# Two transformer blocks with sink attention, differential attention and expert layers

A Trainium2 kernel in Tile, and a series of changes to it. Each change is traced through the code, then its result is given.

The kernel runs 256 tokens through two blocks: attention with a sink, a gated feed-forward, then differential attention beside a gated unit, followed by expert layers that pick the top 16 candidates. Most matmul weights arrive by DMA into `raw` tiles and are split into a high and a low part, and `mm3`, `gemm_n` and `tile_mm` sum three matmuls per split weight slice in the eight `mm` banks of PSUM. The work between matmuls is interleaved by hand: `todo` holds closures that `do_next` runs between weight tiles, `pending` holds the `ada` generators that `pump` advances, and `st` passes tiles between the attention stages. Semaphores and slots are generated from the tile accesses, and a slot is released only after every access to its tile. The `ab` groups fill `qT`, `kT`, `vA`, `gu` and `gv`, `gate_steps` and `d_out` fill the `cat` operands, and `gemm_n` multiplies those in `AB_OUT_ORDER`.

## The inputs

The reference program's inputs, by name, type and shape:

~~~text
x: float32 [1, 256, 1024]
c: float32 [1, 1024]
rel_bias: float32 [32, 16]
att_w_qkv: float32 [1, 1024, 1536]
att_w_o: float32 [1, 1024, 1024]
att_sink: float32 [1, 16]
ret_w_in: float32 [0, 1024, 6144]
ret_w_o: float32 [0, 2048, 1024]
ret_decay_fwd: float32 [0, 4]
ret_decay_bwd: float32 [0, 4]
ada_w: float32 [1, 1024, 6144]
ada_b: float32 [1, 6144]
mix_norm_pre: float32 [1, 1024]
mix_norm_post: float32 [1, 1024]
ffn_norm_pre: float32 [1, 1024]
ffn_norm_post: float32 [1, 1024]
ffn_w_in: float32 [1, 1024, 5632]
ffn_w_out: float32 [1, 2816, 1024]
c_2: float32 [1, 1024]
ctx_2: float32 [1, 256, 1024]
c_ctx_2: float32 [1024]
ada_w_2: float32 [2, 1024, 6144]
ada_b_2: float32 [2, 6144]
ln_g_2: float32 [2, 2, 1024]
ln_b_2: float32 [2, 2, 1024]
ab_w_in_2: float32 [1, 1024, 4096]
ab_w_out_2: float32 [1, 1536, 1024]
diff_lam_2: float32 [1, 4, 64]
diff_norm_g_2: float32 [1, 128]
sgu_ln_g_2: float32 [1, 512]
sgu_ln_b_2: float32 [1, 512]
sgu_w_2: float32 [1, 4, 128, 128]
sgu_b_2: float32 [1, 4, 128]
pool_w_in_2: float32 [1, 1024, 1024]
pool_w_grp_2: float32 [1, 4, 256, 256]
pool_scale_2: float32 [1, 1024]
pool_w_out_2: float32 [1, 1024, 1024]
peer_wq_2: float32 [2, 1024, 2048]
peer_keys_2: float32 [2, 8, 2, 128, 128]
peer_u_2: float32 [2, 16384, 1024]
peer_v_2: float32 [2, 16384, 1024]
~~~

## The kernel

This version passes the check below. Parts that the changes do not touch are left out, as marked.

~~~python
import math
from contextlib import ExitStack
import numpy as np
import concourse.bass as bass
import concourse.tile as tile
from concourse import mybir
from concourse._compat import with_exitstack
F32 = mybir.dt.float32
F32R = mybir.dt.float32r
F16 = mybir.dt.float16
I32 = mybir.dt.int32
U32 = mybir.dt.uint32
AF = mybir.ActivationFunctionType
OP = mybir.AluOpType
AX = mybir.AxisListType.X
P = 128
D = 1024
KD = 8
NTOK = 256
FFT = 22
EPS = 1e-6
LN_EPS = 1e-5
ALPHA = 4.0 ** 0.25
LAM_INIT = 0.8 - 0.6 * math.exp(-0.3 * 0)
NEG = -3.0e38
GSC = 16384.0
PAIRS = [(a, 16 // (a + 1)) for a in range(16)]
NCAND = sum(n for _, n in PAIRS)
C_MPRE, C_MPOST, C_FPRE, C_FPOST = 0, 8, 16, 24
C_AB1, C_AB2 = 32, 80
C_LNG, C_LNB = 176, 208
C_DNG, C_SGUB, C_PSC = 240, 241, 245
NCOLS = 253
K_ID, K_REV, K_COS, K_SIN, K_CAND = 0, 128, 256, 384, 512
NK = 512 + 64
LOOK = 2
class _Weights:
    def __init__(self, plan, load, split):
        self.plan, self.load, self.split = plan, load, split
        self.raw, self.parts = {}, {}
        self.loaded = self.done = self.used = 0
    def load_to(self, n):
        while self.loaded < min(n, len(self.plan)):
            self.raw[self.loaded] = self.load(self.plan[self.loaded][1])
            self.loaded += 1
# ... lines 46 to 53 left out
    def ahead(self, n):
        self.split_to(self.used + n)
    def use(self, key, look=LOOK):
        assert self.plan[self.used][0] == key, (self.plan[self.used][0], key)
        self.split_to(self.used + 1 + look)
        w = self.parts.pop(self.used)
        self.used += 1
        return w
# ... lines 62 to 76 left out
        def u(a, b):
            return [(("u", li, e), t["u"][li, e], None) for e in range(a, b)]
        def v(a, b, raw=()):
            return [(("v", li, e), t["v"][li, e], "raw" if e in raw else None) for e in range(a, b)]
        p += u(0, 112) + v(0, 16) + u(112, 128) + v(16, 64, V_RAW) + v(64, 128)
    return p
AB_ORDER = (2, 0, 6, 7, 3, 4, 1, 5)
AB_OUT_ORDER = (8, 9, 10, 11, 0, 1, 2, 3, 4, 5, 6, 7)
V_RAW = tuple(range(18, 60, 4))
@with_exitstack
def tile_two_blocks(ctx: ExitStack, tc: tile.TileContext, t: dict, taps=None):
# ... lines 88 to 90 left out
    const = ctx.enter_context(tc.tile_pool(name="const", bufs=1))
    p_t4 = ctx.enter_context(tc.tile_pool(name="t4", bufs=4))
    p_raw = ctx.enter_context(tc.tile_pool(name="raw", bufs=5))
    p_hi = ctx.enter_context(tc.tile_pool(name="hi", bufs=3))
    p_lo = ctx.enter_context(tc.tile_pool(name="lo", bufs=3))
    p_h = ctx.enter_context(tc.tile_pool(name="hT", bufs=1))
    p_big = ctx.enter_context(tc.tile_pool(name="big", bufs=7))
    p_s1 = ctx.enter_context(tc.tile_pool(name="s1", bufs=5))
    p_sm = ctx.enter_context(tc.tile_pool(name="sm", bufs=16))
    p_c8 = ctx.enter_context(tc.tile_pool(name="c8", bufs=6))
    p_pk = ctx.enter_context(tc.tile_pool(name="pk", bufs=1))
    ps_mm = ctx.enter_context(tc.tile_pool(name="mm", bufs=8, space=bass.MemoryType.PSUM))
    p_dr = ctx.enter_context(tc.tile_pool(name="dr", bufs=1, space=bass.MemoryType.DRAM))
# ... lines 104 to 106 left out
    def tap(name, src, view=None):
        if name in taps:
            dma(out=taps[name] if view is None else view(taps[name]), in_=src)
    def tap_acc(name, acc):
        if name in taps:
            for i in range(4):
                y = s1(512)
                vec.tensor_copy(out=y, in_=acc[i])
                tap(name, y, lambda a, i=i: a[i // 2 * P:i // 2 * P + P, i % 2 * 512:i % 2 * 512 + 512])
    def mm(shape):
        n = int(np.prod(shape[1:]))
        v = ps_mm.tile([P, 512], F32, tag="mm", name="mm")[:, 0:n]
        return v.rearrange("p (a b) -> p a b", b=shape[2]) if len(shape) == 3 else v
    def t4(n=1024, dt=F32):
        b = p_t4.tile([P, 1024], F32, tag="t4", name="t4")
        return (b if dt == F32 else b.bitcast(dt))[:, 0:n]
    def s1(n=256, dt=F32):
        return p_s1.tile([P, 512], dt, tag="s1", name="s1")[:, 0:n]
    def sm(n):
        return p_sm.tile([P, 16], F32, tag="sm", name="sm")[:, 0:n]
    def c8():
        return p_c8.tile([P, 8], F32, tag="c8", name="c8")
    def big(dt=F32):
        return p_big.tile([P, 4096], dt, tag="big", name="big")
    def big_T(dt, n=16):
        b = big(dt).rearrange("p (k n) -> p k n", n=NTOK)
        return [b[:, i * n:(i + 1) * n, :] for i in range(16 // n)]
    def hT_tiles():
        return (p_h.tile([P, KD, NTOK], F32R, tag="hTh", name="hTh"),
                p_h.tile([P, KD, NTOK], F32R, tag="hTl", name="hTl"))
    def chunks_of(x):
        return [x[:, i // 2, (i % 2) * 512:(i % 2) * 512 + 512] for i in range(4)]
    def load(src):
        r = p_raw.tile([P, 1024], F32, tag="raw", name="raw")
        dma(out=r, in_=src)
        return r
    def hilo(src, hi, lo, eng=None):
        act.activation(out=hi, in_=src, func=AF.Copy)
        (eng or vec).tensor_tensor(out=lo, in0=src, in1=hi.bitcast(F32), op=OP.subtract)
    def split(r, eng):
        hi = p_hi.tile([P, 1024], F32R, tag="hi", name="hi")
        lo = p_lo.tile([P, 1024], F32R, tag="lo", name="lo")
        hilo(r, hi, lo, pool if eng == "pool" else vec)
        return hi, lo
    W = _Weights(_plan(t), load, split)
    def mm3(out, parts):
        n = len(parts)
        for i, (sh, sl, mh, ml) in enumerate(parts):
            pe.matmul(out, lhsT=sh, rhs=mh, start=(i == 0), stop=False)
            pe.matmul(out, lhsT=sh, rhs=ml, start=False, stop=False)
            pe.matmul(out, lhsT=sl, rhs=mh, start=False, stop=(i == n - 1))
    def gemm_t(out, w, hT):
        wh, wl = [x.rearrange("p (k c) -> p k c", c=P) for x in w]
        mm3(out, [(wh[:, k, :], wl[:, k, :], hT[0][:, k, :], hT[1][:, k, :]) for k in range(KD)])
    def gemm_n(acc, sT, w, first, last, halves=(0, 1)):
        (sh, sl), (wh, wl) = sT, w
        cs = [slice(c * 512, c * 512 + 512) for c in range(2)]
        for hf in halves:
            o = acc[hf * 2:hf * 2 + 2]
            tk = slice(hf * P, hf * P + P)
            for c in range(2):
                pe.matmul(o[c], lhsT=sh[:, tk], rhs=wh[:, cs[c]], start=first, stop=last and wl is None)
            if wl is None:
                continue
            for c in range(2):
                pe.matmul(o[c], lhsT=sh[:, tk], rhs=wl[:, cs[c]], start=False, stop=False)
            for c in range(2):
                pe.matmul(o[c], lhsT=sl[:, tk], rhs=wh[:, cs[c]], start=False, stop=last)
    TAIL = 2
    def gemm_rows(acc, sTs, keys, first=True, pumps=0):
        n = len(sTs)
        for k in range(n - TAIL):
            gemm_n(acc, sTs[k], W.use(keys[k]), first and k == 0, False)
            pump(pumps)
        return [(sTs[k], W.use(keys[k], n - k)) for k in range(n - TAIL, n)]
    def gemm_tail(acc, tail, hf):
        for i, (sT, w) in enumerate(tail):
            gemm_n(acc, sT, w, False, i == len(tail) - 1, (hf,))
    fill_q = []
    credit = [0.0]
    def fill(budget):
        credit[0] = min(credit[0] + budget, 3.0) if fill_q else 0.0
        while fill_q and credit[0] > 0:
            c, f = fill_q.pop(0)
            f()
            credit[0] -= c
    def fill_all():
        while fill_q:
            fill_q.pop(0)[1]()
    pending = []
    def pump(n):
        while n > 0 and pending:
            try:
                next(pending[0])
                n -= 1
            except StopIteration:
                pending.pop(0)
    def drain():
        pump(10 ** 6)
    mods = [const.tile([P, 48], F32, name=f"mod{i}") for i in range(4)]
    def ada(w, row, mod, bcol, chunks, group=8, loaded=None):
        chunks = list(chunks)
        nxt = None if loaded else load(w[chunks[0]])
        for i, j in enumerate(chunks):
            if loaded:
                r = loaded[i]
            else:
                r = nxt
                if i + 1 < len(chunks):
                    nxt = load(w[chunks[i + 1]])
            vec.scalar_tensor_tensor(out=r, in0=r, scalar=1.0, in1=row, op0=OP.mult, op1=OP.mult,
                                     accum_out=mod[:, j:j + 1])
            if j % group == group - 1:
                s = slice(j - group + 1, j + 1)
                vec.tensor_tensor(out=mod[:, s], in0=mod[:, s], in1=cols[:, bcol + s.start:bcol + s.stop], op=OP.add)
            yield
    def silu_row(row):
        act.activation(out=row, in_=row, func=AF.Silu)
        return row
    def row_of(col8):
        out = t4()
        for q in range(2):
            b = mm([P, 4, P])
            for i in range(4):
                pe.matmul(b[:, i, :], lhsT=col8[:, q * 4 + i:q * 4 + i + 1].to_broadcast([P, P]), rhs=ident,
                          start=True, stop=True)
            act.activation(out=out[:, q * 512:q * 512 + 512], in_=b.rearrange("p a b -> p (a b)"), func=AF.Copy)
        return out
    def row_dma(src):
        r = t4()
        dma(out=r, in_=src.partition_broadcast(P))
        return r
    def cmul(a, b):
        o = c8()
        vec.tensor_tensor(out=o, in0=a, in1=b, op=OP.mult)
        return o
# ... lines 243 to 254 left out
    def T_banks(qs=range(4)):
        return {q: mm([P, 2, NTOK]) for q in qs}
    def T_half(bs, src, hf):
        for q, b in bs.items():
            for i in range(2):
                dc = q * 2 + i
                pe.transpose(b[:, i, hf * P:hf * P + P], src[:, hf, dc * P:dc * P + P], ident)
    def T_out(bs, sc, sh, dst, tapname=None, on_vec=(1, 3)):
        for q, b in bs.items():
            f = s1(512).rearrange("p (a b) -> p a b", b=NTOK)
# ... lines 265 to 273 left out
            hilo(f, dst[0][:, q * 2:q * 2 + 2, :], dst[1][:, q * 2:q * 2 + 2, :])
    def rsqrt(out, var, eps, mul=1.0):
        n = out.shape[-1]
        v = sm(n)
        vec.tensor_scalar(out=v, in0=var, scalar1=mul, scalar2=eps, op0=OP.mult, op1=OP.add)
        pool.tensor_tensor(out=out, in0=v, in1=mhalf[:, 0:n], op=OP.pow)
    def rms_scale(chunks):
# ... lines 281 to 287 left out
        return r
    def rms_mul(src, dst, hf, r):
        c, d = [chunks_of(z)[hf * 2:hf * 2 + 2] for z in (src, dst)]
        act.activation(out=d[0], in_=c[0], func=AF.Copy, scale=r)
        vec.tensor_scalar(out=d[1], in0=c[1], scalar1=r, scalar2=None, op0=OP.mult)
    def rms_half(src, dst, hf):
        rms_mul(src, dst, hf, rms_scale(chunks_of(src)[hf * 2:hf * 2 + 2]))
    def rms_rows(acc, row, hf):
        r = rms_scale(acc[hf * 2:hf * 2 + 2])
        y = [s1(512) for _ in range(2)]
        for i in range(2):
            vec.tensor_tensor(out=y[i], in0=acc[hf * 2 + i], in1=row[:, i * 512:i * 512 + 512], op=OP.mult)
        return y, r
    def rms_residual(yr, X, hf):
        y, r = yr
        for i, x in enumerate(chunks_of(X)[hf * 2:hf * 2 + 2]):
            vec.scalar_tensor_tensor(out=x, in0=y[i], scalar=r, in1=x, op0=OP.mult, op1=OP.add)
    def ln_stats(src):
        n = src.shape[-1]
        k = n // 512
        st_ = p_c8.tile([P, 2, 6], F32, tag="st", name="st")
        for i in range(k):
            vec.bn_stats(out=st_[:, i, :], in_=src[:, i * 512:i * 512 + 512])
        mv = sm(2)
        vec.bn_aggr(out=mv, in_=st_[:, 0:k, :])
        r = sm(1)
        rsqrt(r, mv[:, 1:2], LN_EPS)
        return mv[:, 0:1], r
# ... lines 316 to 327 left out
    def affine(X, n, lgrow, lbrow, engines):
        for i, (xc, nn) in enumerate(zip(chunks_of(X), chunks_of(n))):
            s = slice((i % 2) * 512, (i % 2) * 512 + 512)
            e = engines[i]
            e.tensor_tensor(out=xc, in0=nn, in1=lgrow[:, s], op=OP.mult)
            e.tensor_tensor(out=xc, in0=xc, in1=lbrow[:, s], op=OP.add)
    cols = const.tile([P, NCOLS], F32, name="cols")
    kst = const.tile([P, NK], F32, name="kst")
    xn = big().rearrange("p (z s d) -> p z s d", z=2, s=2)
    X, N = xn[:, 0], xn[:, 1]
    xspill = p_dr.tile([NTOK, D], F32, name="xspill")
    crow = t4()
    dma(out=crow, in_=t["c"].partition_broadcast(P))
    mhalf = const.tile([P, 2], F32, name="mhalf")
# ... lines 342 to 349 left out
    def kv_load(k):
        dma(out=kvw[:, k * 1024:k * 1024 + 1024], in_=t["att_kv"][k])
# ... lines 352 to 367 left out
    rb = const.tile([32, 16], F32, name="rb")
    sink = const.tile([P, 16], F32, name="sink")
    oh = t4(512)
    msk = t4(512)
    btab = p_dr.tile([16, 512], F32, name="btab")
# ... lines 373 to 393 left out
    s1c = const.tile([P, 8], F32, name="s1c")
# ... lines 395 to 418 left out
    def q_tile(j):
        b = mm([P, NTOK])
        gemm_t(b, W.use(("q", j), 1), hT)
        act.activation(out=qT[:, j, :], in_=b, func=AF.Copy, scale=0.125)
# ... lines 423 to 433 left out
    act.activation(out=vR, in_=b, func=AF.Copy)
    pending.append(ada(t["ada1"], crow, mod1, C_AB1, range(16, 40)))
    oTh, oTl = big_T(F32R, 8)
    pT_all = big()
    pT_buf = [pT_all[:, 512 * i:512 * i + 512].rearrange("p (s q) -> p s q", q=NTOK) for i in range(8)]
    st = {}
    def a_scores(u):
        j, par = divmod(u, 2)
        kt, g = j // 4, j % 4
        head = (2 * kt + par) * 4 + g
# ... lines 444 to 446 left out
        for hf in range(2):
            pe.matmul(b[:, hf, :], lhsT=qT[pr, j, hf * P:hf * P + P], rhs=kT[pr, kt, :], start=True, stop=True)
        lg = s1(512).rearrange("p (s q) -> p s q", q=NTOK)
        for hf in range(2):
            vec.tensor_tensor(out=lg[:, hf, :], in0=b[:, hf, :],
                              in1=biases[head // 8][:, head % 8, P * hf:P * hf + NTOK], op=OP.add)
        m = sm(2)
        vec.tensor_reduce(out=m, in_=lg, axis=AX, op=OP.max)
# ... lines 455 to 457 left out
    def a_exp(u):
        lg, nm, sk = st.pop(("l", u))
        dn = sm(4)
        for hf in range(2):
            act.activation(out=lg[:, hf, :], in_=lg[:, hf, :], func=AF.Exp, bias=nm[:, hf:hf + 1],
                           accum_out=dn[:, hf:hf + 1])
        act.activation(out=dn[:, 2:4], in_=nm, func=AF.Exp, bias=sk)
        st["e", u] = lg, dn
    def a_norm(u):
        lg, dn = st.pop(("e", u))
        rc = sm(2)
        vec.tensor_tensor(out=rc, in0=dn[:, 0:2], in1=dn[:, 2:4], op=OP.add)
        vec.reciprocal(out=rc, in_=rc)
        vec.tensor_scalar(out=lg[:, 0, :], in0=lg[:, 0, :], scalar1=rc[:, 0:1], scalar2=None, op0=OP.mult)
        act.activation(out=lg[:, 1, :], in_=lg[:, 1, :], func=AF.Copy, scale=rc[:, 1:2])
        st["p", u] = lg
    def a_transpose(u):
        lg = st.pop(("p", u))
        b = mm([P, 2, NTOK])
        for s in range(2):
            for hf in range(2):
                pe.transpose(b[:, s, hf * P:hf * P + P], lg[:, hf, s * P:s * P + P], ident)
        pT = pT_buf[u % 8]
        act.activation(out=pT, in_=b, func=AF.Copy)
        st["t", u] = pT
    def a_values(u):
        j, par = divmod(u, 2)
        pT = st.pop(("t", u))
        if par == 0:
            st["o", j] = mm([P, NTOK])
# ... lines 488 to 492 left out
    def a_out(j):
        hilo(st.pop(("o", j)), oTh[:, j, :], oTl[:, j, :])
    acc_o = []
    def o_tile(k):
        if k == 0:
            acc_o.extend(mm([P, 512]) for _ in range(4))
        gemm_n(acc_o, (oTh[:, k, :], oTl[:, k, :]), W.use(("o", k)), k == 0, False)
    for u in range(16 + 5):
# ... lines 501 to 504 left out
        if u < 16:
            a_scores(u)
        if u >= 5 and u % 2 == 1 and (u - 5) // 2 < 8:
            a_out((u - 5) // 2)
        if u % 2:
# ... lines 510 to 514 left out
        if u < 16:
            a_exp(u)
        if u % 2 == 0 and u // 2 + 1 < 8:
            q_tile(u // 2 + 1)
        if u >= 16:
            o_tile(u - 16)
        pump(2 if u in (13, 17, 20) else 1)
    acc = acc_o
    prow = row_of(prow_c)
# ... lines 524 to 530 left out
    s2c, b2c = fold(mod1[:, 32:40], mod1[:, 24:32], cols[:, C_FPRE:C_FPRE + 8])
    yr.append(rms_rows(acc, prow, 1))
    r0 = rms_scale(chunks_of(X)[0:2])
    rms_residual(yr[1], X, 1)
# ... lines 535 to 540 left out
    W.ahead(2)
    tap("x1a", X, lambda a: a.rearrange("(s p) d -> p s d", p=P))
    hT = hT_tiles()
    T_out(bs, s2c, b2c, hT)
    cT = big_T(F32R, 8)
    CB = big()
# ... lines 547 to 553 left out
    mod2, mod3, modc = mods[1], mods[2], mods[3]
    pending.append(ada(t["ada2"][0], ccrow, modc, C_AB2, range(0, 16)))
    pending.append(ada(t["ada1"], crow, mod1, C_AB1, range(40, 48)))
    pending.append(ada(t["ada2"][0], crow2, mod2, C_AB2, range(0, 48)))
    uh, ul = big_T(F32R)[0], big_T(F32R)[0]
    uh2, ul2 = big_T(F32R, 8)
    uT = [(uh[:, j, :], ul[:, j, :]) if j < 16 else (uh2[:, j - 16, :], ul2[:, j - 16, :]) for j in range(FFT)]
    def ff_post(j, b):
        a = s1()
        act.activation(out=a, in_=b[:, 0, :], func=AF.Silu)
        u = s1()
        vec.tensor_tensor(out=u, in0=a, in1=b[:, 1, :], op=OP.mult)
        hilo(u, uT[j][0], uT[j][1])
    prev = None
    for j in range(FFT):
        b = mm([P, 2, NTOK])
        gemm_t(b[:, 0, :], W.use(("fi", j, 0)), hT)
        if j == 0:
            silu_row(ccrow)
            silu_row(crow2)
        if prev is not None:
            ff_post(*prev)
        pump(2 if j % 4 == 3 else 1)
        gemm_t(b[:, 1, :], W.use(("fi", j, 1)), hT)
        prev = (j, b)
# ... lines 579 to 587 left out
    for k in range(FFT - 4):
        gemm_n(acc, uT[k], W.use(("fo", k)), k == 0, False)
        pump(1 if k % 4 else 0)
    prow = row_of(cmul(mod1[:, 40:48], cols[:, C_FPOST:C_FPOST + 8]))
    tail = gemm_rows(acc, uT[-4:], [("fo", k) for k in range(FFT - 4, FFT)], False, 1)
# ... lines 593 to 603 left out
    W.ahead(2)
    tap("block1", X, lambda a: a.rearrange("(s p) d -> p s d", p=P))
    hT = hT_tiles()
    T_out(bs, sc, sh, hT, "ab_hx")
    QB = big()
    qT = QB[:, 0:2048].rearrange("p (h n) -> p h n", n=NTOK)
    gv = QB[:, 2048:3072].rearrange("p (s c) -> p s c", c=512)
    gu = QB[:, 3072:4096].rearrange("p (s c) -> p s c", c=512)
    kT = big().rearrange("p (h n) -> p h n", n=512)
    vA = big().rearrange("p (s c) -> p s c", c=D)
    lam = const.tile([P, 4], F32, name="lam")
    def rope(o, hf):
# ... lines 616 to 620 left out
        r3 = r.rearrange("p (g z f) -> p g z f", z=2, f=32)
        tb = s1(512).rearrange("p (z g f) -> p z g f", z=2, f=32)
        vec.tensor_tensor(out=tb[:, 0], in0=bb, in1=sn, op=OP.mult)
        vec.tensor_tensor(out=tb[:, 1], in0=a, in1=sn, op=OP.mult)
        vec.tensor_tensor(out=r3[:, :, 0, :], in0=a, in1=cs, op=OP.mult)
        vec.tensor_tensor(out=r3[:, :, 1, :], in0=bb, in1=cs, op=OP.mult)
        pool.tensor_tensor(out=r3[:, :, 0, :], in0=r3[:, :, 0, :], in1=tb[:, 0], op=OP.subtract)
        pool.tensor_tensor(out=r3[:, :, 1, :], in0=r3[:, :, 1, :], in1=tb[:, 1], op=OP.add)
        return r
    def nat_T(r, dst):
        b = mm([P, 4, P])
        for i in range(4):
            pe.transpose(b[:, i, :], r[:, i * P:i * P + P], ident)
        act.activation(out=dst, in_=b, func=AF.Copy)
    todo = []
    def do_next():
        if todo:
            todo.pop(0)()
    def ab_evac(gidx, o4):
        q4 = gidx % 2 * 4
        q5 = gidx % 2 * 512
        if gidx < 4:
            dst, off = (qT, 0) if gidx < 2 else (kT, 256)
            rs = {}
            def rot(hf):
                rs[hf] = rope(o4[hf], hf)
            def ctx_copy(hf):
                rs[2 + hf] = t4(512)
                act.activation(out=rs[2 + hf], in_=o4[2 + hf], func=AF.Copy)
            todo.append(lambda: rot(0))
            todo.append(lambda: rot(1))
            todo.append(lambda: nat_T(rs[0], dst[:, q4:q4 + 4, off:off + P]))
            todo.append(lambda: nat_T(rs[1], dst[:, q4:q4 + 4, off + P:off + 2 * P]))
            if gidx >= 2:
                todo.append(lambda: [ctx_copy(hf) for hf in range(2)])
                todo.append(lambda: [nat_T(rs[2 + hf], dst[:, q4:q4 + 4, hf * P:hf * P + P]) for hf in range(2)])
        elif gidx < 6:
            todo.insert(0, lambda: [act.activation(out=vA[:, (i + 2) % 4, q5:q5 + 512], in_=o4[i], func=AF.Copy)
                                 for i in range(4)])
        else:
            todo.append(lambda: [act.activation(out=(gu if gidx == 6 else gv)[:, hf, :], in_=o4[hf],
                                                func=AF.Gelu_apprx_tanh) for hf in range(2)])
    def ab_group(gidx, pumps=0):
        kvg = 2 <= gidx < 6
        if not kvg:
            do_next()
        o4 = [mm([P, 512]) for _ in range(4 if kvg else 2)]
        srcs = [(hT, 0, o4[0]), (hT, 1, o4[1])]
        if kvg:
            srcs = [(cT, 0, o4[2]), (cT, 1, o4[3])] + srcs
        def tile_mm(k2, w, srcs):
            wh, wl = w
            for (s, hf, o) in srcs:
                tk = slice(hf * P, hf * P + P)
                for kk in range(2):
                    k = k2 * 2 + kk
                    c = slice(kk * 512, kk * 512 + 512)
                    pe.matmul(o, lhsT=s[0][:, k, tk], rhs=wh[:, c], start=(k == 0), stop=False)
                    pe.matmul(o, lhsT=s[0][:, k, tk], rhs=wl[:, c], start=False, stop=False)
                    pe.matmul(o, lhsT=s[1][:, k, tk], rhs=wh[:, c], start=False, stop=(k == 7))
        for k2 in range(4):
            tile_mm(k2, W.use(("ab", gidx, k2)), srcs)
            for _ in range(len(srcs) // 2):
                do_next()
            pump(int((k2 + 1) * pumps) - int(k2 * pumps))
        ab_evac(gidx, o4)
    def lam_prep():
        lamv = t4(256)
        dma(out=lamv, in_=t["diff_lam"].partition_broadcast(P))
        for i in range(2):
            vec.scalar_tensor_tensor(out=s1(64), in0=lamv[:, i * 128:i * 128 + 64], scalar=1.0,
                                     in1=lamv[:, i * 128 + 64:i * 128 + 128], op0=OP.mult, op1=OP.mult,
                                     accum_out=lam[:, i:i + 1])
        act.activation(out=lam[:, 0:2], in_=lam[:, 0:2], func=AF.Exp)
        vec.tensor_tensor(out=lam[:, 2:3], in0=lam[:, 0:1], in1=lam[:, 1:2], op=OP.subtract)
        vec.tensor_scalar(out=lam[:, 3:4], in0=lam[:, 2:3], scalar1=LAM_INIT, scalar2=-1.0, op0=OP.add, op1=OP.mult)
    dng = const.tile([P, 1], F32, name="dng")
    vec.tensor_scalar(out=dng, in0=cols[:, C_DNG:C_DNG + 1], scalar1=1.0 - LAM_INIT, scalar2=None, op0=OP.mult)
    c1 = big_T(F32R)[0]
    cat = {}
    for i in range(4):
        cat[i] = (c1[:, i, :], c1[:, 8 + i, :])
        cat[8 + i] = (c1[:, 4 + i, :], c1[:, 12 + i, :])
    def gate_steps():
        sws = s1(512).rearrange("p (g c) -> p g c", c=P)
        dma(out=sws, in_=t["sgu_w"])
        ln = ccrow
        dma(out=ln, in_=t["sgu_ln"].partition_broadcast(P))
        yield
        for hf in range(2):
            mu, rs = ln_stats(gv[:, hf, :])
            vec.tensor_scalar(out=gv[:, hf, :], in0=gv[:, hf, :], scalar1=mu, scalar2=rs, op0=OP.subtract, op1=OP.mult)
            vec.tensor_tensor(out=gv[:, hf, :], in0=gv[:, hf, :], in1=ln[:, 0:512], op=OP.mult)
            vec.tensor_tensor(out=gv[:, hf, :], in0=gv[:, hf, :], in1=ln[:, 512:1024], op=OP.add)
            yield
        for hf in range(2):
            b = mm([P, 4, P])
            for g in range(4):
                pe.matmul(b[:, g, :], lhsT=sws[:, g, :], rhs=gv[:, hf, g * P:g * P + P], start=True, stop=True)
            for g in range(4):
                vec.scalar_tensor_tensor(out=gu[:, hf, g * P:g * P + P], in0=b[:, g, :],
                                         scalar=cols[:, C_SGUB + g:C_SGUB + g + 1],
                                         in1=gu[:, hf, g * P:g * P + P], op0=OP.add, op1=OP.mult)
            yield
        for g2 in range(2):
            b = mm([P, 2, NTOK])
            for i in range(2):
                g = g2 * 2 + i
                for hf in range(2):
                    pe.transpose(b[:, i, hf * P:hf * P + P], gu[:, hf, g * P:g * P + P], ident)
            s = slice(4 + g2 * 2, 6 + g2 * 2)
            hilo(b, c1[:, s, :], c1[:, 8 + s.start:8 + s.stop, :])
            yield
    while len(pending) > 1:
        pump(1)
    pending.append(ada(t["ada2"][1], crow2, mod3, C_AB2 + 48, range(0, 8)))
    for gidx, pumps in zip(AB_ORDER, (1, .5, .5, .5, 2, 2, .5, 2)):
        ab_group(gidx, pumps)
        if gidx == 7:
            gate = gate_steps()
            todo.extend([lambda: next(gate, None)] * 7)
    lam_prep()
    while todo:
        do_next()
    drain()
    def d_scores(u):
        h, hf = divmod(u, 2)
        e2 = t4()
        e = [e2[:, 0:512], e2[:, 512:1024]]
        ms, bk = [], []
        for m in range(2):
            b = mm([P, 512])
            pr = slice(64 * m, 64 * m + 64)
            pe.matmul(b, lhsT=qT[pr, h, hf * P:hf * P + P], rhs=kT[pr, h, :], start=True, stop=True)
            bk.append(b)
        mx = sm(2)
        for m in range(2):
            vec.tensor_reduce(out=mx[:, m:m + 1], in_=bk[m], axis=AX, op=OP.max)
        vec.tensor_scalar(out=mx, in0=mx, scalar1=-0.125, scalar2=None, op0=OP.mult)
        st["s", u] = e, bk, mx
    def d_exp(u):
        e, bk, mx = st.pop(("s", u))
        dn = sm(2)
        for m in range(2):
            act.activation(out=e[m], in_=bk[m], func=AF.Exp, bias=mx[:, m:m + 1], scale=0.125,
                           accum_out=dn[:, m:m + 1])
        st["e", u] = e, dn
    def d_scale(u):
        e, dn = st.pop(("e", u))
        rc = sm(2)
        vec.reciprocal(out=rc, in_=dn)
        vec.tensor_tensor(out=rc[:, 1:2], in0=rc[:, 1:2], in1=lam[:, 3:4], op=OP.mult)
        act.activation(out=e[1], in_=e[1], func=AF.Copy, scale=rc[:, 1:2])
        st["m", u] = e, rc
    def d_mix(u):
        e, rc = st.pop(("m", u))
        vec.scalar_tensor_tensor(out=e[0], in0=e[0], scalar=rc[:, 0:1], in1=e[1], op0=OP.mult, op1=OP.add)
        st["p", u] = e[0]
    def d_transpose(u):
        p = st.pop(("p", u))
        b = mm([P, 4, P])
        for s in range(4):
            pe.transpose(b[:, s, :], p[:, s * P:s * P + P], ident)
        aT = rp[u % 4].rearrange("p (s q) -> p s q", q=P)
        act.activation(out=aT, in_=b, func=AF.Copy)
        st["t", u] = aT
    def d_values(u):
        h, hf = divmod(u, 2)
        aT = st.pop(("t", u))
        if hf == 0:
            st["o", h] = mm([P, 4, P])
        ob = st["o", h]
        for s in range(4):
            pe.matmul(ob[:, hf, :], lhsT=aT[:, s, :], rhs=vA[:, s, h * P:h * P + P], start=(s == 0), stop=(s == 3))
    def d_squares(h):
        ob = st["o", h]
        ss = sm(2)
        for z in range(2):
            act.activation(out=s1(P), in_=ob[:, z, :], func=AF.Square, accum_out=ss[:, z:z + 1])
        st["q", h] = ss
    def d_rms(h):
        r = sm(2)
        rsqrt(r, st.pop(("q", h)), LN_EPS, 1.0 / P)
        st["r", h] = r
    def d_on(h):
        ob, r = st["o", h], st.pop(("r", h))
        on = s1()
        for z in range(2):
            vec.tensor_scalar(out=on[:, z * P:z * P + P], in0=ob[:, z, :], scalar1=r[:, z:z + 1], scalar2=None,
                              op0=OP.mult)
        st["n", h] = on
    def d_flip(h):
        on = st.pop(("n", h))
        b = st["o", h].rearrange("p a b -> p (a b)")[:, 256:512]
        for z in range(2):
            pe.transpose(b[:, z * P:z * P + P], on[:, z * P:z * P + P], ident)
    def d_out(h):
        b = st.pop(("o", h)).rearrange("p a b -> p (a b)")[:, 256:512]
        f = s1()
        act.activation(out=f, in_=b, func=AF.Copy, scale=dng)
        hilo(f, cat[h][0], cat[h][1])
    def at(u, first, step=2, n=8):
        h, odd = divmod(u - first, step)
        return h if not odd and 0 <= h < n else None
    acc = None
    c2 = big_T(F32R)[0]
    for i in range(4):
        cat[4 + i] = (c2[:, i, :], c2[:, 4 + i, :])
    ab_out = list(AB_OUT_ORDER)
    for u in range(16 + 6):
        if u == 16:
            grow = row_of(mod2[:, 16:24])
        if 0 <= u - 1 < 16:
            d_scale(u - 1)
        if at(u, 6) is not None:
            d_on(at(u, 6))
        if at(u, 5) is not None:
            d_squares(at(u, 5))
        if u < 16:
            d_scores(u)
        if at(u, 7) is not None:
            d_out(at(u, 7))
        if at(u, 5) is not None:
            d_rms(at(u, 5))
        if u < 16:
            d_exp(u)
        if 0 <= u - 1 < 16:
            d_mix(u - 1)
        if 0 <= u - 2 < 16:
            d_transpose(u - 2)
        for _ in range((2, 2, 2, 1, 1, 1)[u - 16] if u >= 16 else 0):
            if acc is None:
                acc = [mm([P, 512]) for _ in range(4)]
            k = ab_out.pop(0)
            gemm_n(acc, cat[k], W.use(("abo", k)), k == 8, False)
        if 0 <= u - 3 < 16:
            d_values(u - 3)
        if at(u, 6) is not None:
            d_flip(at(u, 6))
    tail = gemm_rows(acc, [cat[k] for k in ab_out], [("abo", k) for k in ab_out], False)
    iota4 = const.tile([P, P, 4], F16, name="iota4")
    iota_f = s1(512)
    dma(out=iota_f, in_=t["iota"])
    vec.tensor_copy(out=iota4, in_=iota_f.rearrange("p (i n) -> p i n", n=4))
    def peer(li, hT, mod, before_a, ada_next):
        A = {}
        qhb, scr = big(), big()
        qh = qhb.rearrange("p (g n) -> p g n", n=NTOK)
        sc_ = scr.rearrange("p (s g k) -> p s g k", g=16, k=P)
        keys = []
        for i in range(2):
            kt_ = t4()
            dma(out=kt_, in_=t["keys"][li][:, i * 1024:i * 1024 + 1024])
            keys.append(kt_.rearrange("p (g k) -> p g k", k=P))
        top_t = t4()
        tv = top_t[:, 0:512].rearrange("p (r k) -> p r k", k=16)
        ti = top_t[:, 512:1024].bitcast(U32).rearrange("p (r k) -> p r k", k=16)
        tops = {}
        pk16 = p_pk.tile([P, 4, NTOK], F16, tag="pk16", name="pk16")
        def grp(g):
            return A[g].rearrange("p (i n) -> p i n", n=NTOK)
        def q_group(g):
            b = mm([P, NTOK])
            gemm_t(b, W.use(("wq", li, g)), hT)
            return b
        def q_evac(g, b):
            act.activation(out=qh[:, g, :], in_=b, func=AF.Copy)
        def s_group(g):
            b = mm([P, 2, P])
            for hf in range(2):
                pe.matmul(b[:, hf, :], lhsT=qh[:, g, hf * P:hf * P + P], rhs=keys[g // 8][:, g % 8, :],
                          start=True, stop=True)
            act.activation(out=sc_[:, :, g, :], in_=b, func=AF.Copy)
            fill_q.append((2.1, lambda: top16([(sc_[:, hf, g, :], tv[:, hf * 16 + g, :], ti[:, hf * 16 + g, :])
                                               for hf in range(2)])))
        def top16(rows):
# ... lines 897 to 910 left out
        def cands(part):
# ... lines 912 to 914 left out
            if part == 0:
                tops["b"] = t4()
                vec.tensor_copy(out=tif, in_=ti.rearrange("p r k -> p (r k)"))
                vec.tensor_scalar(out=ti4[:, :, 0, :], in0=ti4[:, :, 0, :], scalar1=float(P), scalar2=None, op0=OP.mult)
            dst, src, eng = ((cs, tv4, vec), (ci, ti4, pool))[part]
            off = 0
            for a in range(9):
                n = PAIRS[a][1] if a < 8 else 8
                x, y = ((src[:, :, 1, 0:n], src[:, :, 0, a:a + 1]) if a < 8 else (src[:, :, 0, 8:16], src[:, :, 1, 0:1]))
                eng.tensor_tensor(out=dst[:, :, off:off + n], in0=x, in1=y.to_broadcast([P, 16, n]), op=OP.add)
                off += n
        def bs_bp():
            b = tops["b"]
            return (b[:, 0:256].rearrange("p (h k) -> p h k", k=16),
                    b[:, 256:512].bitcast(U32).rearrange("p (h k) -> p h k", k=16))
        def best(h):
            bs, bp = bs_bp()
            top16([(cs[:, i, :], bs[:, i, :], bp[:, i, :]) for i in (h, h + 1)])
        def eq_of(h):
            o = (h % 4) * 800
            return scr[:, o:o + 800].rearrange("p (k c) -> p k c", c=NCAND)
        def pick_eq(h):
# ... lines 937 to 940 left out
            vec.tensor_tensor(out=eq, in0=bpf[:, h, :].unsqueeze(2).to_broadcast([P, 16, NCAND]),
                              in1=cand_iota.unsqueeze(1).to_broadcast([P, 16, NCAND]), op=OP.is_equal)
            pool.tensor_tensor(out=eq, in0=eq, in1=ci[:, h, :].unsqueeze(1).to_broadcast([P, 16, NCAND]), op=OP.mult)
        def pick_sum(h):
            vec.tensor_reduce(out=idx[:, h * 16:h * 16 + 16], in_=eq_of(h), axis=AX, op=OP.add)
        def gates():
            bs, bp = bs_bp()
            vec.tensor_tensor(out=gt, in0=bs, in1=bs[:, :, 0:1].to_broadcast([P, 16, 16]), op=OP.subtract)
            act.activation(out=gt, in_=gt, func=AF.Exp)
        def decode():
# ... lines 951 to 957 left out
            dn = sm(16)
            vec.tensor_reduce(out=dn, in_=gt, axis=AX, op=OP.add)
            vec.reciprocal(out=dn, in_=dn)
            vec.scalar_tensor_tensor(out=gt, in0=gt, scalar=GSC, in1=dn.unsqueeze(2).to_broadcast([P, 16, 16]),
                                     op0=OP.mult, op1=OP.mult)
        def picks_T():
            for q, src in enumerate([i12[:, 0:256], i12[:, 256:512], gt.rearrange("p h k -> p (h k)")]):
                b = mm([P, NTOK])
                for hf in range(2):
                    pe.transpose(b[:, hf * P:hf * P + P], src[:, hf * P:hf * P + P], ident)
                act.activation(out=pk16[:, q, :], in_=b, func=AF.Copy)
                if q == 2:
                    vec.tensor_tensor(out=pk16[:, 3, :], in0=b, in1=pk16[:, 2, :], op=OP.subtract)
        def queue_topk():
            fill_q.append((2.0, lambda: cands(0)))
            fill_q.append((0.5, lambda: cands(1)))
            for h in range(0, 16, 2):
                fill_q.append((1.4, lambda h=h: best(h)))
            fill_q.append((0.3, gates))
            for h in range(18):
                fill_q.append((1.8, lambda h=h: [h < 16 and pick_eq(h), h >= 2 and pick_sum(h - 2)]))
            fill_q.append((2.5, decode))
            fill_q.append((0.5, picks_T))
        held = {}
        def g_hot(c, n0):
            sl = slice(n0, n0 + 8)
            def v(q):
                return pk16[:, q, sl].rearrange("p (a n) -> p a n", n=4).unsqueeze(2)
# ... lines 986 to 997 left out
        def g_mm(c, n0):
            o2, oh_, ol_ = held.pop(("hot", n0))
            b = mm([P, 8, 64])
            for n in range(8):
                a, m = divmod(n, 4)
                pe.matmul(b[:, n, :], lhsT=o2[:, a, :, m], rhs=oh_[:, a, :, m], start=True, stop=False)
                pe.matmul(b[:, n, :], lhsT=o2[:, a, :, m], rhs=ol_[:, a, :, m], start=False, stop=True)
            held["g", n0] = b
        def g_mult(c, n0):
            b = held.pop(("g", n0))
            for gg in range(4):
                ag = grp(c * 4 + gg)[:, :, n0:n0 + 8]
                vec.scalar_tensor_tensor(out=ag, in0=b[:, :, gg * 16:gg * 16 + 16].rearrange("p n i -> p i n"),
                                         scalar=1.0 / GSC, in1=ag, op0=OP.mult, op1=OP.mult)
        def queue_g(c):
            def step(i):
                if i >= 1 and i <= 32:
                    g_mm(c, (i - 1) * 8)
                if i < 32:
                    g_hot(c, i * 8)
                if i >= 2:
                    g_mult(c, (i - 2) * 8)
            for i in range(34):
                fill_q.append((1.9, lambda i=i: step(i)))
        a_post = []
        def a_tile(e):
# ... lines 1024 to 1027 left out
            while a_post:
                a_post.pop(0)()
            if e % 2 == 1:
                g, o, b = e // 16, (e % 16) - 1, held.pop("a")
                if g not in A:
                    A[g] = big()
                a_post.append(lambda: act.activation(out=grp(g)[:, o:o + 2, :], in_=b, func=AF.Gelu_apprx_tanh))
        def a_flush():
            while a_post:
                a_post.pop(0)()
        def w_pair(e2):
            w = grp(e2 // 8)[:, (e2 % 8) * 2:(e2 % 8) * 2 + 2, :]
            wh = s1(512, F32R).rearrange("p (a n) -> p a n", n=NTOK)
            wl = s1(512, F32R).rearrange("p (a n) -> p a n", n=NTOK)
            hilo(w, wh, wl)
            held["w", e2] = wh, wl
        def v_tile(e, nxt=True):
            if ("w", e // 2) not in held:
                w_pair(e // 2)
            w = W.use(("v", li, e), min(LOOK, P - 1 - e))
            wh, wl = held["w", e // 2]
            sT = (wh[:, e % 2, :], wl[:, e % 2, :])
            if w[1] is None:
                sT = (grp(e // 16)[:, e % 16, :], None)
            if e % 2 == 1:
                held.pop(("w", e // 2))
            if nxt and e % 2 == 0 and e + 2 < P:
                held_next.append(e // 2 + 1)
            if e < P - TAIL:
                gemm_n(acc, sT, w, e == 0, False)
                if e % 2 == 0 and held_next:
                    w_pair(held_next.pop())
            else:
                tail.append((sT, w))
        held_next, tail = [], []
        prev = None
        for g in range(17):
            if g < 16:
                b = q_group(g)
            if prev is not None:
                s_group(prev)
            if g < 16:
# ... lines 1070 to 1126 left out
        def before_a():
            affine(X, n, *rows, [pool] * 4)
            dma(out=xspill.rearrange("(s p) d -> p s d", p=P), in_=X)
# ... lines 1130 to 1139 left out
    def crow_next():
        row = row_dma(t["c_2"])
        silu_row(row)
        yield from ada(t["ada2"][1], row, mod3, C_AB2 + 48, range(8, 48))
    banks = {}
    def to_pool(hf, n):
        if hf == 0:
            banks.update(T_banks())
        T_half(banks, n, hf)
        W.ahead(1 + hf)
    xn, rows = layer_tail(0, acc, tail, grow, mod2, xn, to_pool, crow_next)
    X, N = xn[:, 0], xn[:, 1]
# ... lines 1152 to 1156 left out
    PB = big()
# ... lines 1158 to 1203 left out
    X, N = xn[:, 0], xn[:, 1]
# ... lines 1205 to 1207 left out
def _t5_bucket(rel):
    n = np.abs(rel)
    nf = np.maximum(n, 1).astype(np.float32)
    large = 8 + (np.log(nf / np.float32(8)) / np.float32(math.log(128 / 8)) * np.float32(8)).astype(np.int32)
    large = np.minimum(large, 15)
    return np.where(rel > 0, 16, 0) + np.where(n < 8, n, large)
def _shape_constants():
# ... lines 1215 to 1219 left out
    col = np.tile(np.arange(64, dtype=f), 4)
# ... lines 1221 to 1238 left out
    iota = np.tile(np.repeat(np.arange(P), 4).astype(f), (P, 1))
    return {"iota": iota, "kst": kst, "relhot": relhot, "band": band}
def _layout(i):
    def tT(w, n):
        return w.reshape(KD, P, n, P).transpose(2, 1, 0, 3).reshape(n, P, 1024)
    def colv(v):
        return v.reshape(-1, P).T
# ... lines 1246 to 1278 left out
def kernel(**inputs):
# ... lines 1280 to 1284 left out
    for name, a in arrays.items():
        t[name] = nc.dram_tensor(f"in_{name}_dram", a.shape, mybir.dt.from_np(a.dtype), kind="ExternalInput").ap()
    t["out"] = nc.dram_tensor("out_0_dram", (NTOK, D), F32, kind="ExternalOutput").ap()
# ... lines 1288 to 1292 left out
~~~

## The check

Each version is built for the chip and then run in the instruction-level simulator with its race detector on. The run must end, and the outputs must be finite and agree with the reference within bounds. A version can fail by a data race (a PSUM bank conflict among them), a semaphore race, a deadlock, NaN or inf, wrong values, a read of memory that it has not written, or a refusal by the build. The simulator fills memory that was never written with NaN and refuses most reads of bytes that still belong to an earlier tile. Tile gives a tile its slot at its first write; tiles of one tag take their slots in the order in which the code first writes them, while other ready work may be reordered; a deadlock over slots is found when the kernel is built.

## Change 1, to the kernel above

~~~diff
--- before.py
+++ after.py
@@ -649,8 +649,7 @@
                 act.activation(out=rs[2 + hf], in_=o4[2 + hf], func=AF.Copy)
             todo.append(lambda: rot(0))
             todo.append(lambda: rot(1))
-            todo.append(lambda: nat_T(rs[0], dst[:, q4:q4 + 4, off:off + P]))
-            todo.append(lambda: nat_T(rs[1], dst[:, q4:q4 + 4, off + P:off + 2 * P]))
+            todo.append(lambda: [nat_T(rs[hf], dst[:, q4:q4 + 4, off + hf * P:off + hf * P + P]) for hf in range(2)])
             if gidx >= 2:
                 todo.append(lambda: [ctx_copy(hf) for hf in range(2)])
                 todo.append(lambda: [nat_T(rs[2 + hf], dst[:, q4:q4 + 4, hf * P:hf * P + P]) for hf in range(2)])
@@ -682,7 +681,7 @@
             tile_mm(k2, W.use(("ab", gidx, k2)), srcs)
             for _ in range(len(srcs) // 2):
                 do_next()
-            pump(int((k2 + 1) * pumps) - int(k2 * pumps))
+            pump(pumps)
         ab_evac(gidx, o4)
     def lam_prep():
         lamv = t4(256)
@@ -710,9 +709,9 @@
         for hf in range(2):
             mu, rs = ln_stats(gv[:, hf, :])
             vec.tensor_scalar(out=gv[:, hf, :], in0=gv[:, hf, :], scalar1=mu, scalar2=rs, op0=OP.subtract, op1=OP.mult)
-            vec.tensor_tensor(out=gv[:, hf, :], in0=gv[:, hf, :], in1=ln[:, 0:512], op=OP.mult)
-            vec.tensor_tensor(out=gv[:, hf, :], in0=gv[:, hf, :], in1=ln[:, 512:1024], op=OP.add)
-            yield
+            pool.tensor_tensor(out=gv[:, hf, :], in0=gv[:, hf, :], in1=ln[:, 0:512], op=OP.mult)
+            pool.tensor_tensor(out=gv[:, hf, :], in0=gv[:, hf, :], in1=ln[:, 512:1024], op=OP.add)
+        yield
         for hf in range(2):
             b = mm([P, 4, P])
             for g in range(4):
@@ -734,11 +733,11 @@
     while len(pending) > 1:
         pump(1)
     pending.append(ada(t["ada2"][1], crow2, mod3, C_AB2 + 48, range(0, 8)))
-    for gidx, pumps in zip(AB_ORDER, (1, .5, .5, .5, 2, 2, .5, 2)):
+    for gidx, pumps in zip(AB_ORDER, (2, 0, 1, 1, 2, 2, 1, 2)):
         ab_group(gidx, pumps)
         if gidx == 7:
             gate = gate_steps()
-            todo.extend([lambda: next(gate, None)] * 7)
+            todo.extend([lambda: next(gate, None)] * 6)
     lam_prep()
     while todo:
         do_next()
@@ -765,15 +764,12 @@
             act.activation(out=e[m], in_=bk[m], func=AF.Exp, bias=mx[:, m:m + 1], scale=0.125,
                            accum_out=dn[:, m:m + 1])
         st["e", u] = e, dn
-    def d_scale(u):
+    def d_mix(u):
         e, dn = st.pop(("e", u))
         rc = sm(2)
         vec.reciprocal(out=rc, in_=dn)
         vec.tensor_tensor(out=rc[:, 1:2], in0=rc[:, 1:2], in1=lam[:, 3:4], op=OP.mult)
-        act.activation(out=e[1], in_=e[1], func=AF.Copy, scale=rc[:, 1:2])
-        st["m", u] = e, rc
-    def d_mix(u):
-        e, rc = st.pop(("m", u))
+        vec.tensor_scalar(out=e[1], in0=e[1], scalar1=rc[:, 1:2], scalar2=None, op0=OP.mult)
         vec.scalar_tensor_tensor(out=e[0], in0=e[0], scalar=rc[:, 0:1], in1=e[1], op0=OP.mult, op1=OP.add)
         st["p", u] = e[0]
     def d_transpose(u):
@@ -792,15 +788,14 @@
         ob = st["o", h]
         for s in range(4):
             pe.matmul(ob[:, hf, :], lhsT=aT[:, s, :], rhs=vA[:, s, h * P:h * P + P], start=(s == 0), stop=(s == 3))
-    def d_squares(h):
+    def d_rms(h):
         ob = st["o", h]
         ss = sm(2)
+        jk = s1()
         for z in range(2):
-            act.activation(out=s1(P), in_=ob[:, z, :], func=AF.Square, accum_out=ss[:, z:z + 1])
-        st["q", h] = ss
-    def d_rms(h):
+            act.activation(out=jk[:, 0:P], in_=ob[:, z, :], func=AF.Square, accum_out=ss[:, z:z + 1])
         r = sm(2)
-        rsqrt(r, st.pop(("q", h)), LN_EPS, 1.0 / P)
+        rsqrt(r, ss, LN_EPS, 1.0 / P)
         st["r", h] = r
     def d_on(h):
         ob, r = st["o", h], st.pop(("r", h))
@@ -809,54 +804,43 @@
             vec.tensor_scalar(out=on[:, z * P:z * P + P], in0=ob[:, z, :], scalar1=r[:, z:z + 1], scalar2=None,
                               op0=OP.mult)
         st["n", h] = on
-    def d_flip(h):
+    def d_out(h):
         on = st.pop(("n", h))
-        b = st["o", h].rearrange("p a b -> p (a b)")[:, 256:512]
+        b = st.pop(("o", h)).rearrange("p a b -> p (a b)")[:, 256:512]
         for z in range(2):
             pe.transpose(b[:, z * P:z * P + P], on[:, z * P:z * P + P], ident)
-    def d_out(h):
-        b = st.pop(("o", h)).rearrange("p a b -> p (a b)")[:, 256:512]
         f = s1()
-        act.activation(out=f, in_=b, func=AF.Copy, scale=dng)
+        vec.tensor_scalar(out=f, in0=b, scalar1=dng, scalar2=None, op0=OP.mult)
         hilo(f, cat[h][0], cat[h][1])
-    def at(u, first, step=2, n=8):
-        h, odd = divmod(u - first, step)
-        return h if not odd and 0 <= h < n else None
     acc = None
     c2 = big_T(F32R)[0]
     for i in range(4):
         cat[4 + i] = (c2[:, i, :], c2[:, 4 + i, :])
     ab_out = list(AB_OUT_ORDER)
-    for u in range(16 + 6):
+    for u in range(16 + 7):
         if u == 16:
             grow = row_of(mod2[:, 16:24])
-        if 0 <= u - 1 < 16:
-            d_scale(u - 1)
-        if at(u, 6) is not None:
-            d_on(at(u, 6))
-        if at(u, 5) is not None:
-            d_squares(at(u, 5))
         if u < 16:
             d_scores(u)
-        if at(u, 7) is not None:
-            d_out(at(u, 7))
-        if at(u, 5) is not None:
-            d_rms(at(u, 5))
+        if 0 <= u - 1 < 16:
+            d_mix(u - 1)
         if u < 16:
             d_exp(u)
-        if 0 <= u - 1 < 16:
-            d_mix(u - 1)
-        if 0 <= u - 2 < 16:
-            d_transpose(u - 2)
-        for _ in range((2, 2, 2, 1, 1, 1)[u - 16] if u >= 16 else 0):
+        for _ in range((2, 2, 2, 1, 1, 1, 1)[u - 16] if u >= 16 else 0):
             if acc is None:
                 acc = [mm([P, 512]) for _ in range(4)]
             k = ab_out.pop(0)
             gemm_n(acc, cat[k], W.use(("abo", k)), k == 8, False)
+        if 0 <= u - 2 < 16:
+            d_transpose(u - 2)
         if 0 <= u - 3 < 16:
             d_values(u - 3)
-        if at(u, 6) is not None:
-            d_flip(at(u, 6))
+        if u >= 5 and u % 2 == 1 and (u - 5) // 2 < 8:
+            d_on((u - 5) // 2)
+        if u >= 4 and u % 2 == 0 and (u - 4) // 2 < 8:
+            d_rms((u - 4) // 2)
+        if u >= 6 and u % 2 == 0 and (u - 6) // 2 < 8:
+            d_out((u - 6) // 2)
     tail = gemm_rows(acc, [cat[k] for k in ab_out], [("abo", k) for k in ab_out], False)
     iota4 = const.tile([P, P, 4], F16, name="iota4")
     iota_f = s1(512)
~~~

The change regroups the `ab_evac` and `gate_steps` work, alters the pump counts, and merges and reorders the attention stages over 23 iterations of `u`. Two things are to be checked: whether six `next(gate, None)` calls run every part of `gate_steps`, and whether each `cat[k]` is written by `d_out` before the `gemm_n` that reads it in the new order.

`gate_steps` now stops once after the loads, once after both `gv` halves, twice in the `sws` loop and twice in the `g2` loop, six times in all. Call 6 runs `g2 = 1`, whose `hilo` fills `c1[:, 6:8]` and `c1[:, 14:16]`. The gelu entry and the six calls make seven entries, and `ab_group(3)` makes eight `do_next()` calls, so every part runs before the attention loop.

Unit `2h + 1` of `d_values` runs at `u = 2h + 4`, and `d_rms(h)` follows it in that iteration. `d_on(h)` runs at `2h + 5` and `d_out(h)` at `2h + 6`, so each `st` entry exists when it is popped. `d_out` writes `cat[0]` to `cat[7]` at `u` = 6, 8, 10, 12, 14, 16, 18 and 20.

The `gemm_n` counts from `u == 16` take 8, 9; 10, 11; 0, 1; then 2, 3, 4 and 5 at `u` = 19 to 22. `cat[5]`, written at 16, is read at 22. `gemm_rows` takes 6 and 7 after the loop. Every operand is written before its read. In the order written, the attention loop holds at most seven `mm` banks: four of `acc`, two `("o", h)` banks and one of `d_transpose`.

Verdict: it passes the check.

Result: the version passed the check.

## Change 2, on top of change 1

~~~diff
--- before.py
+++ after.py
@@ -649,7 +649,8 @@
                 act.activation(out=rs[2 + hf], in_=o4[2 + hf], func=AF.Copy)
             todo.append(lambda: rot(0))
             todo.append(lambda: rot(1))
-            todo.append(lambda: [nat_T(rs[hf], dst[:, q4:q4 + 4, off + hf * P:off + hf * P + P]) for hf in range(2)])
+            todo.append(lambda: nat_T(rs[0], dst[:, q4:q4 + 4, off:off + P]))
+            todo.append(lambda: nat_T(rs[1], dst[:, q4:q4 + 4, off + P:off + 2 * P]))
             if gidx >= 2:
                 todo.append(lambda: [ctx_copy(hf) for hf in range(2)])
                 todo.append(lambda: [nat_T(rs[2 + hf], dst[:, q4:q4 + 4, hf * P:hf * P + P]) for hf in range(2)])
@@ -681,7 +682,7 @@
             tile_mm(k2, W.use(("ab", gidx, k2)), srcs)
             for _ in range(len(srcs) // 2):
                 do_next()
-            pump(pumps)
+            pump(int((k2 + 1) * pumps) - int(k2 * pumps))
         ab_evac(gidx, o4)
     def lam_prep():
         lamv = t4(256)
@@ -709,9 +710,9 @@
         for hf in range(2):
             mu, rs = ln_stats(gv[:, hf, :])
             vec.tensor_scalar(out=gv[:, hf, :], in0=gv[:, hf, :], scalar1=mu, scalar2=rs, op0=OP.subtract, op1=OP.mult)
-            pool.tensor_tensor(out=gv[:, hf, :], in0=gv[:, hf, :], in1=ln[:, 0:512], op=OP.mult)
-            pool.tensor_tensor(out=gv[:, hf, :], in0=gv[:, hf, :], in1=ln[:, 512:1024], op=OP.add)
-        yield
+            vec.tensor_tensor(out=gv[:, hf, :], in0=gv[:, hf, :], in1=ln[:, 0:512], op=OP.mult)
+            vec.tensor_tensor(out=gv[:, hf, :], in0=gv[:, hf, :], in1=ln[:, 512:1024], op=OP.add)
+            yield
         for hf in range(2):
             b = mm([P, 4, P])
             for g in range(4):
@@ -733,11 +734,11 @@
     while len(pending) > 1:
         pump(1)
     pending.append(ada(t["ada2"][1], crow2, mod3, C_AB2 + 48, range(0, 8)))
-    for gidx, pumps in zip(AB_ORDER, (2, 0, 1, 1, 2, 2, 1, 2)):
+    for gidx, pumps in zip(AB_ORDER, (1, .5, .5, .5, 2, 2, .5, 2)):
         ab_group(gidx, pumps)
         if gidx == 7:
             gate = gate_steps()
-            todo.extend([lambda: next(gate, None)] * 6)
+            todo.extend([lambda: next(gate, None)] * 7)
     lam_prep()
     while todo:
         do_next()
~~~

The change splits the paired `nat_T` entry in two, restores fractional pump counts, moves two `gv` operations from `pool` to `vec`, and yields once per half in `gate_steps`. Two things are to be checked: whether seven `next(gate, None)` calls match the yields of `gate_steps`, and whether `mod2` and `mod3` get all their pending `ada` steps before they are read.

`gate_steps` stops once after the loads, once per `gv` half, twice in the `sws` loop and twice in the `g2` loop: 1 + 2 + 2 + 2 = 7. The seventh call runs the `hilo` of `g2 = 1` and stops at the last `yield`. When `ab_group(3)` starts, `todo` holds the gelu entry of group 7 and these seven calls, and its 4 × 2 `do_next()` calls run all eight. The split `nat_T` entries are spent as well: the six entries of group 3 fit into the eight calls of `ab_group(4)`, so every bank of group 3 is read there.

`int((k2 + 1) * pumps) - int(k2 * pumps)` gives 0, 1, 0, 1 for `.5`, and whole steps for 1 and 2, so `pump` always receives an integer. Whatever remains in `pending` is run by `drain()`, which stands after the `while todo` loop and calls `pump(10 ** 6)`. `row_of(mod2[:, 16:24])` comes at `u == 16`, and `mod2` goes to `layer_tail` later still. For `mod3`, the pending generator covers columns 0 to 7, and `drain()` finishes it before `layer_tail`. Both tiles have their pending steps.

Verdict: it passes the check.

Result: the version passed the check.

## Change 3, on top of change 2

~~~diff
--- before.py
+++ after.py
@@ -713,6 +713,7 @@
             vec.tensor_tensor(out=gv[:, hf, :], in0=gv[:, hf, :], in1=ln[:, 0:512], op=OP.mult)
             vec.tensor_tensor(out=gv[:, hf, :], in0=gv[:, hf, :], in1=ln[:, 512:1024], op=OP.add)
             yield
+        yield
         for hf in range(2):
             b = mm([P, 4, P])
             for g in range(4):
@@ -738,7 +739,7 @@
         ab_group(gidx, pumps)
         if gidx == 7:
             gate = gate_steps()
-            todo.extend([lambda: next(gate, None)] * 7)
+            todo.extend([lambda: next(gate, None)] * 8)
     lam_prep()
     while todo:
         do_next()
~~~

The change adds a bare `yield` between the `gv` loop and the `sws` loop of `gate_steps` and queues eight `next(gate, None)` entries instead of seven. Two things are to be checked: whether the eight calls reach the last `hilo` into `c1`, and whether the `mm` banks can be freed in turn when the longer `todo` queue runs into the next `ab_group`.

`gate_steps` now stops 1 + 2 + 1 + 2 + 2 = 8 times and eight calls are queued, so call 8 is the one that runs `g2 = 1` and its `hilo` into `c1`. All parts are queued.

With the gelu entry, `todo` holds nine entries, and `ab_group(3)` runs eight. Call 8 is left over, and `ab_evac(3)` appends `rot(0)`, `rot(1)`, two `nat_T`, `ctx_copy` and the context `nat_T` behind it. The four `o4` banks of group 3 are therefore still unread. In `ab_group(4)` the first `tile_mm` writes four more, so all eight `mm` slots are held. Then call 8 asks for a ninth bank for its `pe.transpose`.

The `hilo` of call 8 waits for those transposes on `act` and `vec`. The Trainium skill's PSUM page states that ScalarE and VectorE queues are strict FIFO and that matmuls start in program order. Behind that `hilo`, in the order of the code, stand the `rope` work on `vec` and `ctx_copy` on `act`, which alone release group 3. Group 4's banks are read only after its remaining matmuls, behind the transposes. In that order the circle is closed.

Verdict: it deadlocks.

Result: the version deadlocked.

~~~text
DeadlockException: Deadlock detected!
Tile mm_4224 (needed by I-4225, InstMatmult from kernel.py::731) is waiting for a slot of tag 'mm' (without tag= or offset=, a tile's tag is its name) of pool 'mm' (bufs=8); all of that tag's slots are held by mm_3989, mm_3990, mm_3991, mm_3992, mm_4190, mm_4191, mm_4192, mm_4193.
Tile raw_4249 (needed by I-4250, InstDMACopy from kernel.py::141) is waiting for a slot of tag 'raw' (without tag= or offset=, a tile's tag is its name) of pool 'raw' (bufs=5); all of that tag's slots are held by raw_4142, raw_4187, raw_4198, raw_4239, raw_4242.
If the tiles on a line above must be live at the same time, raise bufs= for their tag or give some of them another tag.
  line 1274, in kernel: with tile.TileContext(nc) as tc:
~~~
